# A change to a kernel

A Trainium2 kernel in raw Bass. Each change is traced through the code before it is run; then its result is given, and at the end why.

## The inputs

From the reference program:

~~~python
D_MODEL = 2048
BATCH = 1
SEQ = 256
DEPTH = 2
HEAD_DIM = 128
MIX_WIDTH = 2048
Q_BLOCK = 128
ROPE_THETA = 10000.0
EPS = 1e-6
MASKED = -1e30
FORCED = 1e9
NSA_HEADS = 8
NSA_KV_GROUPS = 2
NSA_CMP_LEN = 32
NSA_CMP_STRIDE = 16
NSA_CMP_HIDDEN = 256
NSA_SEL_LEN = 64
NSA_SEL_TOPN = 16
NSA_WINDOW = 512
DIFF_HEADS = 4
DIFF_QK_DIM = 64
DIFF_V_DIM = 128
DSA_HEADS = 12
DSA_KV_HEADS = 4
IDX_HEADS = 16
IDX_DIM = 64
DSA_TOPK_MAX = 256
MEM_HEADS = 4
MEM_LEN = 256
EVEN_SPLITS = (
    NSA_HEADS * HEAD_DIM,
    6 * NSA_KV_GROUPS * HEAD_DIM,
    NSA_HEADS * 3,
    NSA_HEADS * HEAD_DIM,
    DIFF_HEADS * 2 * DIFF_QK_DIM,
    DIFF_HEADS * 2 * DIFF_QK_DIM,
    DIFF_HEADS * DIFF_V_DIM,
    DIFF_HEADS * DIFF_V_DIM,
    MEM_HEADS * HEAD_DIM,
    MEM_HEADS * HEAD_DIM,
)
EVEN_IN = sum(EVEN_SPLITS)
ODD_IN = sum(ODD_SPLITS)
N_GROUPS = 4
GROUP_WIDTH = D_MODEL // N_GROUPS
HEAD_DIM_2 = 64
N_HEADS = GROUP_WIDTH // HEAD_DIM_2
RET_CHUNK = 128
HGRN_CHUNK = 32
def setup_inputs(seed=0):
    out = dict(first_inputs(seed))
    for name, value in second_inputs(seed + 1).items():
        if name != "x":
            out[name + "_2"] = value
    return out
def setup_inputs(seed=0):
    import zlib
    import numpy as np
    out = dict(_drawn_inputs(seed))
    spreads = {}
    factors = {'mem_norm_gain': 8.0,
     'mem_qk_gain': 6.76,
     'nsa_qk_gain': 4.892,
     'diff_qk_gain': 2.739,
     'diff_lambda': 3.585,
     'diff_subln_gain': 3.161,
     'dsa_qk_gain': 7.308,
     'mlstm_conv_b_2': 17.848,
     'mlstm_i_bias_2': 8.0,
     'rwkv_k_k_2': 64.0,
     'rwkv_ln_b_2': 13.369,
     'norm_post_mix_2': 2.727,
     'norm_post_ffn_2': 3.017,
     'hgrn_lb_logits_2': 4.503,
     'hgrn_norm_w_2': 4.988,
     'mlstm_norm_w_2': 7.411,
     'rwkv_w_up_2': 4.309,
     'rwkv_k_a_2': 4.41,
     'rwkv_ln_w_2': 5.288}
    for name, (base, spread) in spreads.items():
        noise = np.random.default_rng([zlib.crc32(name.encode()), seed]).standard_normal(out[name].shape)
        drawn = base * np.exp(spread * noise) if base else spread * noise
        out[name] = jnp.asarray(drawn.astype(out[name].dtype))
    for name, factor in factors.items():
        out[name] = (out[name] * factor).astype(out[name].dtype)
    return out
~~~

## The kernel

This version passes the check below. Parts that the changes do not touch are left out, as marked.

~~~python
import concourse.bass as bass
from concourse import mybir
from contextlib import ExitStack
from dataclasses import dataclass, field
import math
import numpy as np
F32 = mybir.dt.float32
F32R = mybir.dt.float32r
U32 = mybir.dt.uint32
ALU = mybir.AluOpType
ACT = mybir.ActivationFunctionType
AX = mybir.AxisListType
P = 128
S = 256
T = S // P
D = 2048
KC = D // P
TILE = 512
UNIT = 2
AHEAD = 3
HIGH = AHEAD + 1
RAW = 6
# ... lines 23 to 27 left out
EVEN = dict(a_q=0, a_kv=1024, a_g=2560, a_z=2584, b_q=3608, b_k=4120, b_v=4632, b_z=5144, m_q=5656, m_z=6168)
EVEN_IN = 6680
ODD = dict(c_q=0, c_k=1536, c_v=2048, i_q=2560, i_k=3584, i_w=3648, c_z=3664, m_q=5200, m_z=5712)
# ... lines 31 to 42 left out
LEVELS = 7
# ... lines 44 to 49 left out
RW, HG, ML, RT = 0, 3584, 7680, 11808
# ... lines 51 to 108 left out
def expected_at(marks):
    return max([expected.get((id(sem), value), 0.0) for sem, value in marks], default=0.0)
# ... lines 111 to 115 left out
    def count(self, ins, when=0.0):
# ... lines 117 to 122 left out
class Line(Counter):
# ... lines 124 to 127 left out
    def wait_ge(self, *marks):
        self.clock = max(self.clock, expected_at(marks))
        for sem, value in marks:
            if value > self.passed.get(id(sem), 0):
                self.eng.wait_ge(sem, value)
                self.passed[id(sem)] = value
    def ran(self, ins):
        one = ins.ins
        n = columns(one.ins[0] if isinstance(one, mybir.InstTensorReduce) else one.outs[0])
        self.clock += self.start + self.column * n * (6 if isinstance(one, mybir.InstReciprocal) else 1)
        return ins
    def did(self, ins):
        return self.count(self.ran(ins), self.clock)
# ... lines 141 to 145 left out
    def ran(self, ins):
        one = ins.ins
        n = columns(one.outs[0])
        if one.is_transpose:
            n = max(2 * n, 240)
        else:
            n = n + 32 if one.ins[0].dtype == F32R else max(4 * n + 24, 536)
        self.clock += n / 2400
        return ins
    def did(self, ins):
        return self.count(ins, self.clock + DRAIN)
# ... lines 157 to 159 left out
    def ran(self, ins):
        one = ins.ins
        need = self.SETS.get(one.func, self.table)
        if need != self.table:
            self.table, self.clock = need, self.clock + 1.3
        if len(one.outs) > 1:
            self.clock += 0.19
        return super().ran(ins)
class Powers(Line):
    def ran(self, ins):
        if isinstance(ins.ins, mybir.InstTensorTensor) and ins.ins.op == ALU.pow:
            self.clock += 0.165 * columns(ins.ins.outs[0])
        return super().ran(ins)
# ... lines 173 to 220 left out
class Program:
# ... lines 222 to 235 left out
            self.act = Activations(nc.scalar, sem("act_done"), 0.2, 0.00085)
            self.dve = Line(nc.vector, sem("dve_done"))
# ... lines 238 to 291 left out
    def c(self, name):
        at, w = self.C["offs"][name]
        return self.const[:, at:at + w]
# ... lines 295 to 301 left out
    def ready(self, names, *lines):
# ... lines 303 to 305 left out
    def meet(self):
        lines = (self.pe, self.act, self.dve, self.pool)
        marks = [q.now() for q in lines]
        yield marks
        for q in lines:
            q.wait_ge(*marks)
# ... lines 312 to 340 left out
    def stream_first(self, at):
# ... lines 342 to 344 left out
        marks = [self.load_mark[self.g] if blk.kind == "plain" else self.low_mark[self.g]]
        if u + self.k == 0:
            marks += self.bank_free[blk.banks[self.n]]
        if blk.kind != "plain":
            marks += blk.AT.ready[blk.k0 + u * UNIT + self.k]
        begin = max(self.pe.clock, expected_at(marks))
        return (at > begin + SLACK or self.dve.clock > begin + DVE_LEAD or self.act.clock > begin + ACT_LEAD)
    def add(self, block):
# ... lines 353 to 356 left out
    def tokens(self, name, AT, W, row0, rows, col, width, evac, need=None, scale=None):
        banks = (0, 1) if self.pair == 0 else (2, 3)
        self.pair = 1 - self.pair
        self.add(Block(name, "tokens", self.by_unit(W, row0, rows, col, width), rows // (UNIT * P), width, banks, evac,
                       AT, row0 // P, need, scale))
    def features(self, name, AT, W, col, chunks, evac, bank0=0, scale=None):
        self.pair = 0
        self.add(Block(name, "features", self.by_unit(W, 0, D, col, chunks * P), D // (UNIT * P), chunks * P,
                       tuple(range(bank0, bank0 + chunks)), evac, AT, 0, None, scale))
    def load(self, g):
# ... lines 367 to 377 left out
        self.load_mark[g] = self.loaded[i].count(self.nc.sync.dma_start(dst, blk.src[u]), self.sp.clock + 2.2)
    def split(self, g):
# ... lines 380 to 383 left out
        raw, high = self.raw[g % RAW][:, :, 0:w], self.w_high[g % HIGH][:, :, 0:w]
# ... lines 385 to 387 left out
        self.high_mark[g] = self.high_split.count(act.ran(nc.scalar.activation(high, raw, ACT.Copy)), act.clock)
        self.no_low.append(g)
    def lows(self, least=-1):
        nc, dve = self.nc, self.dve
        while self.no_low:
# ... lines 393 to 396 left out
            raw, high, low = self.raw[g % RAW][:, :, 0:w], self.w_high[g % HIGH][:, :, 0:w], self.w_low[g % RAW][:, :, 0:w]
            dve.wait_ge(self.high_mark[g])
            self.low_mark[g] = self.low_split.count(dve.ran(nc.vector.tensor_tensor(low, raw, high.bitcast(F32), ALU.subtract)), dve.clock)
            self.no_low.pop(0)
    def can_run(self, blk, u):
        if blk.need is not None and blk.need not in self.ended:
# ... lines 403 to 407 left out
        if blk.scale is not None and u == blk.n - 1 and (blk.scale.row_mark if blk.kind == "features" else blk.scale.mark) is None:
# ... lines 409 to 411 left out
        return all(blk.AT.ready[blk.k0 + u * UNIT + c] is not None for c in range(UNIT))
    def fill(self, must):
        for i in range(3):
# ... lines 415 to 417 left out
            if blk.kind != "tokens" or blk.AT.ready[blk.k0 + u * UNIT] is not None:
                continue
            piece = blk.AT.pieces.get(blk.k0 + u * UNIT)
            if piece is not None and piece[0] in self.ended and self.complete(piece[1]):
# ... lines 422 to 429 left out
                self.turn(blk.AT, blk.k0 + u * UNIT, piece[2], free[0])
            return
    def step(self):
# ... lines 433 to 449 left out
        if u == blk.n - 1:
            blk.done.append(blk.evac(n, blk.banks[n], mark))
        return True
    def plain_unit(self, g, blk, u):
        nc, pe = self.nc, self.pe
        wv = self.raw[g % RAW][:, :, :].rearrange("p c n -> p (c n)").rearrange("p (l n) -> p l n", l=4)
        bank = self.ps[blk.banks[0]]
# ... lines 457 to 460 left out
        for l in range(4):
            k = u * 4 + l
            ins = pe.ran(nc.tensor.matmul(bank[0:R2, 0:CMP_HID], blk.AT[:, k, :, :].rearrange("p g c -> p (g c)"), wv[:, l, :],
# ... lines 464 to 466 left out
    def chunk_matmuls(self, g, blk, u, n, c):
        nc, pe, w, b = self.nc, self.pe, blk.width, blk.banks[n]
        high, low = self.w_high[g % HIGH], self.w_low[g % RAW]
# ... lines 470 to 474 left out
        pe.wait_ge(*blk.AT.ready[k])
        for x, y in ((0, 0), (1, 0), (0, 1)):
            wt, xt = (high, low)[y], (blk.AT.high, blk.AT.low)[x]
# ... lines 478 to 489 left out
    def scaled_out(self, dst, rs, pieces=None):
        nc, act = self.nc, self.act
        def evac(n, b, mark):
            d = dst(n)
            act.wait_ge(mark, rs.mark)
            for lo, hi, func in pieces or ((0, d.shape[-1], ACT.Copy),):
                m = act.did(nc.scalar.activation(d[:, lo:hi], self.ps[b][:, lo:hi], func, scale=rs.cols[:, n:n + 1]))
# ... lines 497 to 499 left out
    def features_out(self, dst, rs):
        nc, dve = self.nc, self.dve
        def evac(n, b, mark):
            dve.wait_ge(mark, rs.row_mark)
            m = dve.did(nc.vector.tensor_tensor(dst(n), self.ps[b][:, 0:S], rs.row, ALU.mult))
# ... lines 505 to 507 left out
    def into_x(self, nb, squares=None):
        nc, act, dve = self.nc, self.act, self.dve
        def evac(n, b, mark):
            xv = self.x[:, n, nb * TILE:(nb + 1) * TILE]
            dve.wait_ge(mark)
            m = dve.did(nc.vector.tensor_tensor(xv, xv, self.ps[b][:, :], ALU.add))
            self.bank_free[b] = [m]
            if squares is not None:
                act.wait_ge(m)
                self.add_square(xv, squares[:, n * 4 + nb:n * 4 + nb + 1], self.junk, 0)
            return m
        return evac
    def into_acc(self, nb, first, squares=None):
        nc, act, dve = self.nc, self.act, self.dve
        def evac(n, b, mark):
            av = self.acc_mix[nb][:, n, :]
            if first:
                act.wait_ge(mark)
                m = act.did(nc.scalar.activation(av, self.ps[b][:, :], ACT.Copy))
                self.acc_copied = m
            else:
                dve.wait_ge(mark, self.acc_copied)
                m = dve.did(nc.vector.tensor_tensor(av, av, self.ps[b][:, :], ALU.add))
            self.bank_free[b] = [m]
            if squares is not None:
                act.wait_ge(m)
                self.add_square(av, squares[:, n * 4 + nb:n * 4 + nb + 1], self.junk, 0)
                if n == 1 and nb:
                    self.times_gain(nb - 1)
            return m
        return evac
    def times_gain(self, nb):
        nc, dve = self.nc, self.dve
        dve.wait_ge(self.gain_landed, *self.squared[2 * nb:2 * nb + 2])
        for t in range(T):
            av = self.acc_mix[nb][:, t, :]
            m = dve.did(nc.vector.tensor_tensor(av, av, self.gain_row[:, nb * TILE:(nb + 1) * TILE], ALU.mult))
        return m
    def inv_rms(self, ss, n, eps=EPS):
        nc, dve, pool = self.nc, self.dve, self.pool
        pool.wait_ge(dve.did(nc.vector.tensor_scalar(ss, ss, 1.0 / n, eps, ALU.mult, ALU.add)))
# ... lines 549 to 551 left out
    def add_square(self, src, col, junk, n):
        nc, act = self.nc, self.act
        act.wait_ge(*self.junk_written.get(n, []))
        m = act.did(nc.scalar.activation(junk, src, ACT.Square, accum_out=col))
        self.junk_written[n] = [m]
        self.squared.append(m)
    def rms_of(self, squares, rs):
        nc, dve = self.nc, self.dve
        dve.wait_ge(*self.squared)
        self.squared = []
        dve.seq(nc.vector.tensor_reduce(rs.cols, squares.rearrange("p (t n) -> p t n", t=T), AX.X, ALU.add))
        rs.mark = self.inv_rms(rs.cols, D)
    def spread(self, rs, bank):
        nc, pe, act = self.nc, self.pe, self.act
        pe.wait_ge(rs.mark, *self.bank_free[bank])
        for t in range(T):
            ins = pe.ran(nc.tensor.matmul(self.ps[bank][:, t * P:(t + 1) * P], rs.cols[:, t:t + 1].broadcast_to([P, P]), self.c("ident"),
                                   start=True, stop=True))
        act.wait_ge(pe.did(ins))
        rs.row = self.rs_row[:, :]
        rs.row_mark = act.did(nc.scalar.activation(rs.row, self.ps[bank][:, 0:S], ACT.Copy))
        self.bank_free[bank] = [rs.row_mark]
    def turn(self, AT, c, src, bank, gain=None):
        nc, pe, act, dve = self.nc, self.pe, self.act, self.dve
        ps = self.ps[bank]
        pe.wait_ge(*self.bank_free[bank])
        for j in range(2):
            for t in range(T):
                ins = pe.ran(nc.tensor.transpose(ps[:, (j * T + t) * P:(j * T + t + 1) * P], src(c + j, t), self.c("ident")))
        act.wait_ge(pe.did(ins))
        if gain is None:
            high, low, v = AT.high[:, c:c + 2, :], AT.low[:, c:c + 2, :], ps[:, :].rearrange("p (c s) -> p c s", c=2)
# ... lines 584 to 598 stand in the diff
    def param(self, dram_row, width):
        dst = self.params[:, self.params_at:self.params_at + width]
        self.params_at += width
        self.params_loaded.count(self.nc.scalar.dma_start(dst, dram_row.partition_broadcast(P)))
        return dst
    def start(self):
        nc, A, act = self.nc, self.A, self.act
        self.minus_half = self.stats(32)
        self.coef = self.stats(2)
        self.squares = self.stats(8)
        self.lam = self.stats(4)
        self.lb, self.keep = self.stats(4), self.stats(4)
        self.ends = self.stats(24)
        self.scales = {}
        for n, name in enumerate(("mem", "even", "odd")):
            self.scales[name] = Scale(self.stats(2))
        self.squared, self.junk_written = [], {}
        rows = []
        for i in range(2):
            rows.append((f"norm{i}", A["norm_gain"][i], KC))
        rows.append(("mem", A["mem_norm_gain"], KC))
        for l in range(2):
            rows.append((f"lb{l}", A["hgrn_lb_logits_2"][l], 4))
        rows.append(("v0", A["rwkv_v0_2"][0], 4))
        tiles = [rows]
        for l in range(2):
            rows = []
            for name, n in (("norm_pre_mix_2", KC), ("norm_pre_ffn_2", KC), ("rwkv_mu_2", 14), ("rwkv_w0_2", 4),
                            ("rwkv_a0_2", 4), ("rwkv_k_k_2", 4), ("rwkv_k_a_2", 4), ("rwkv_r_k_2", 4),
                            ("mlstm_conv_b_2", 8)):
                rows.append((f"{name}{l}", A[name][l], n))
            for j in range(4):
                rows.append((f"conv{j}{l}", A["mlstm_conv_w_2"][l, j], 8))
            tiles.append(rows)
        ident_w = self.C["offs"]["ident"][1]
# ... lines 634 to 636 left out
        for k, rows in enumerate(tiles):
            tile, r = self.at(WORK_EVEN + k * P, P), 0
            for name, src, n in rows:
                q, counter = (nc.sync, self.first_loads) if k == 0 else (nc.scalar, self.params_loaded)
                counter.count(q.dma_start(tile[r:r + n, :], src.rearrange("(c p) -> c p", p=P)))
                self.col[name] = self.cols[:, at + r:at + r + n]
                r += n
            self.row_tiles.append((tile, r, at))
# ... lines 645 to 647 left out
        for nb in range(4):
            for t in range(T):
                self.mem_loaded[nb].count(nc.sync.dma_start(self.mem[:, t, nb * TILE:(nb + 1) * TILE],
                                                            A["mem"][0, t * P:(t + 1) * P, nb * TILE:(nb + 1) * TILE]))
    def load_rest(self):
# ... lines 653 to 655 left out
        ident_w = self.C["offs"]["ident"][1]
# ... lines 657 to 670 left out
    def turn_rows(self, k, bank):
# ... lines 672 to 674 left out
        act.wait_ge(pe.did(pe.ran(nc.tensor.transpose(self.ps[bank][:, 0:r], tile[0:r, :], self.c("ident")[0:r, 0:r]))))
        m = act.seq(nc.scalar.activation(self.cols[:, at:at + r], self.ps[bank][:, 0:r], ACT.Copy))
        self.bank_free[bank] = [m]
        return m
    def plan(self):
        A = self.A
# ... lines 681 to 686 left out
        for i in range(2):
            for k, dst in ((0, self.mk[i]), (1, self.memv[i])):
                self.tokens(f"mem{i}.{'kv'[k]}", self.hT_mem, A["mem_w_kv"][i], 0, D, k * 512, 512,
                            self.scaled_out(lambda t, dst=dst: dst[:, t, :], sc["mem"]), scale=sc["mem"])
# ... lines 691 to 693 left out
    def plan_even(self):
        A, E, rs = self.A, EVEN, self.scales["even"]
        W = A["even_w_in"][0]
        pr = self.pr
        def part(name, col, width, pieces=None):
            self.tokens("e." + name, self.hT_even, W, 0, D, col, width,
                        self.scaled_out(lambda t: pr[:, t, col:col + width], rs, pieces), scale=rs)
# ... lines 701 to 711 left out
        for j in range(2):
# ... lines 713 to 715 left out
            self.add(Block(f"cmp{j}", "plain", w1, 8, 256, banks[0:1], self.compressed_out(j), self.blkT[j], 0, f"blk{j}"))
# ... lines 717 to 722 left out
        for k0, cols, name in ((0, [h * HD for h in range(8)], "nsa"), (8, [E["b_q"] + h * HD for h in range(4)], "diff"),
                               (12, [E["m_q"] + h * HD for h in range(4)], "mem0")):
            self.turn_later(self.yT_even, k0, cols, pr, name, "e.m_z")
            for nb in range(4):
                self.tokens(f"e.out_{name}{nb}", self.yT_even, A["w_out"][0], k0 * P, len(cols) * P, nb * TILE, TILE,
                            self.into_x(nb, self.squares if name == "mem0" else None))
    def turn_later(self, AT, k0, cols, pr, name, last):
        for i in range(0, len(cols), 2):
            AT.pieces[k0 + i] = (name, last, lambda k, t: pr[:, t, cols[k - k0]:cols[k - k0] + P])
# ... lines 732 to 739 left out
    def plan_odd(self):
        A, O_, rs = self.A, ODD, self.scales["odd"]
# ... lines 742 to 744 left out
        def part(name, col, width, func=ACT.Copy):
            self.tokens("o." + name, self.hT_odd, W, 0, D, col, width,
                        self.scaled_out(lambda t: po[:, t, col:col + width], rs, ((0, width, func),)), scale=rs)
# ... lines 748 to 758 left out
        for k0, cols, name in ((0, [h * HD for h in range(12)], "dsa"), (12, [O_["m_q"] + h * HD for h in range(4)], "mem1")):
            self.turn_later(self.yT_odd, k0, cols, po, name, "o.m_z")
            for nb in range(4):
                self.tokens(f"o.out_{name}{nb}", self.yT_odd, A["w_out"][1], k0 * P, len(cols) * P, nb * TILE, TILE,
# ... lines 763 to 777 left out
    def first_turns(self):
        nc, A, pe, act, dve, pool = self.nc, self.A, self.pe, self.act, self.dve, self.pool
        self.junk = self.at(WORK_EVEN + 10280, TILE)
# ... lines 781 to 786 left out
        for nb in range(4):
# ... lines 788 to 791 left out
            for c in (4 * nb, 4 * nb + 2):
                self.turn(self.hT_mem, c, lambda k, t: self.mem[:, t, k * P:(k + 1) * P], 4 + c // 2 % 4, self.col["mem"])
            for t in range(T):
                self.add_square(self.mem[:, t, nb * TILE:(nb + 1) * TILE], self.squares[:, t * 4 + nb:t * 4 + nb + 1], self.junk, 0)
# ... lines 796 to 801 left out
        for nb in range(4):
            for c in (4 * nb, 4 * nb + 2):
                self.turn(self.hT_even, c, self.x_chunk, 4 + c // 2 % 4, self.col["norm0"])
                yield
            act.wait_ge(self.scales["mem"].mark)
            for t in range(T):
                self.add_square(self.x[:, t, nb * TILE:(nb + 1) * TILE], self.squares[:, t * 4 + nb:t * 4 + nb + 1], self.junk, 0)
# ... lines 809 to 824 left out
    def turn_x(self, name, rs, AT, gain, spread=False):
        for nb in range(4):
# ... lines 827 to 829 left out
            self.ready([f"{name}{nb}"], self.pe)
            for c in (4 * nb, 4 * nb + 2):
                self.turn(AT, c, self.x_chunk, 4 + c // 2 % 4, gain)
                if nb < 3:
                    yield
        self.rms_of(self.squares, rs)
        yield
        if spread:
            yield
            self.spread(rs, 4)
    def by_head(self, a, d):
        return a.rearrange("p (n d) -> p n d", d=d)
    def prep(self, groups, room, stats):
# ... lines 843 to 847 left out
        for view, heads, d, gain, norm, rope in groups:
            for t in range(T):
                means.append(None)
# ... lines 851 to 856 left out
                dve.wait_ge(act.did(nc.scalar.activation(by_head(buf, d), view(t), ACT.Square, scale=float(d) ** -0.5)))
# ... lines 858 to 865 left out
        for g, (view, heads, d, gain, norm, rope) in enumerate(groups):
# ... lines 867 to 882 left out
            marks = [dve.now()] * T
            for pairs in zip(*todo):
                for t, (o, a, b, op) in enumerate(pairs):
                    dve.wait_ge(marks[t])
                    marks[t] = dve.did(nc.vector.tensor_tensor(o, a, b, op))
                    yield
        dve.wait_ge(*marks)
# ... lines 890 to 913 left out
    def nsa_compress(self):
# ... lines 915 to 919 left out
        for j in range(2):
            yield [*self.bank_free[6]]
            pe.wait_ge(*self.bank_free[6])
            dve.wait_ge(pe.did(pe.ran(nc.tensor.transpose(self.ps[6][:, 0:CMP_LEN], self.pos[j][0:CMP_LEN, :], self.c("ident")[0:CMP_LEN, 0:CMP_LEN]))))
# ... lines 924 to 930 left out
                    ins = pe.ran(nc.tensor.transpose(self.ps[4 + g][:, t * P:(t + 1) * P], pr[:, t, col:col + HD], self.c("ident")))
# ... lines 932 to 940 left out
        for j in range(2):
# ... lines 942 to 946 left out
                ins = pe.ran(nc.tensor.transpose(self.ps[4][:, c * R2:(c + 1) * R2], self.hid[j][0:R2, c * P:(c + 1) * P], self.c("ident")[0:R2, 0:R2]))
# ... lines 948 to 967 left out
            act.wait_ge(pe.did(pe.ran(nc.tensor.transpose(self.ps[6][:, 0:R2], kc[0:R2, :], self.c("ident")[0:R2, 0:R2]))))
# ... lines 969 to 990 left out
                    ins = pe.ran(nc.tensor.transpose(self.ps[4 + c][:, (g * T + t) * P:(g * T + t + 1) * P], pr[:, t, col:col + HD], self.c("ident")))
# ... lines 992 to 998 left out
    def head_norm(self, src, tmp, heads, d, gain, rows=P):
# ... lines 1000 to 1006 left out
    def rope(self, src, dst, heads, d, cos, sin, rows=P):
# ... lines 1008 to 1022 left out
        for i, src in enumerate(sources):
            ins = pe.ran(nc.tensor.transpose(self.ps[6][:, i * P:(i + 1) * P], src, self.c("ident")))
        act.wait_ge(pe.did(ins))
        m = act.did(nc.scalar.activation(dst, self.ps[6][:, 0:len(sources) * P], ACT.Copy))
        self.bank_free[6] = [m]
        return m
    def attention(self, sm, units, stages=()):
# ... lines 1030 to 1041 left out
            ins = pe.ran(nc.tensor.matmul(s["ps"], u["qT"], u["kT"], start=True, stop=True))
            if u.get("mlstm"):
                for c, g in enumerate(u["gates"]):
                    ins = pe.ran(nc.tensor.matmul(self.ps[b][:, S + c * P:S + (c + 1) * P], g.broadcast_to([P, P]), self.c("ident"),
                                           start=True, stop=True))
# ... lines 1047 to 1081 left out
        def weigh_mlstm(i, u, s, k, j):
# ... lines 1083 to 1089 left out
            act.wait_ge(dve.did(nc.vector.tensor_tensor(m, M, u["F"], ALU.add)))
# ... lines 1091 to 1192 left out
    def nsa(self):
# ... lines 1194 to 1203 left out
        turned, first = [self.softmax.qT[:, 0:512], self.softmax.qT[:, 512:1024], self.at(w, 512), self.at(w + 512, 512)], {}
# ... lines 1205 to 1234 left out
    def diff(self):
# ... lines 1236 to 1281 left out
        self.ready(["e.b_z"], dve)
# ... lines 1283 to 1289 left out
    def indexer(self):
# ... lines 1291 to 1303 left out
        self.ready(names, act, dve, pe)
        self.softmax = Softmax(X[:, 5632:6656], X[:, 6656:7680], self.at(w + 2048, 32), X[:, 7680:8192], self.at(w, 1024))
        self.junk = self.at(w + 1024, TILE)
# ... lines 1307 to 1318 left out
        for c in range(8):
# ... lines 1320 to 1325 left out
            for e in range(2):
                for t in range(T):
                    h, half = 2 * c + e, slice(e * HD2, (e + 1) * HD2)
# ... lines 1329 to 1337 left out
                    relued.append(act.did(nc.scalar.activation(r, self.ps[b][:, 0:k], ACT.Relu)))
                    self.bank_free[b] = [relued[n]]
                    dve.wait_ge(relued[n], *added[max(n - 2, 0):n - 1])
                    added.append(dve.did(nc.vector.scalar_tensor_tensor(
                        score[:, t, 0:k], r, po[:, t, O_["i_w"] + h:O_["i_w"] + h + 1], score[:, t, 0:k], ALU.mult, ALU.add)))
# ... lines 1343 to 1345 left out
        for t in range(T):
            s_ = score[:, t, 0:(t + 1) * P]
            dve.did(nc.vector.tensor_tensor(s_, s_, self.causal(t), ALU.subtract))
# ... lines 1349 to 1358 left out
        for t in range(T):
            k = (t + 1) * P
            dve.seq(nc.vector.tensor_scalar(drop[:, t, 0:k], score[:, t, 0:k], -2e38, BIG, ALU.is_gt, ALU.mult))
            dve.seq(nc.vector.tensor_tensor(drop[:, t, 0:k], drop[:, t, 0:k], self.causal(t), ALU.add))
        yield
    def dsa(self):
# ... lines 1365 to 1369 left out
        self.ready(names, act, dve, pe)
# ... lines 1371 to 1385 left out
        def gate(k):
            self.ready([f"o.z{k}"], dve)
            dve.wait_ge(dve.now())
            gated.append(k)
# ... lines 1390 to 1398 left out
        for h in range(12):
# ... lines 1400 to 1404 left out
            for t in range(T):
                at = (h % 2 * T + t) * P
                units.append(dict(group=first, qT=buf[:, at:at + P], dv=HD, keys=(t + 1) * P,
# ... lines 1408 to 1416 left out
    def plan_layer(self, l):
        A = self.A
# ... lines 1419 to 1423 left out
        def rwkv(k):
            self.features(n + "rw" + "rkv"[k], L.hT, W, rw + k * GW, 4, self.features_out(lambda j, k=k: room(M4_AT, 4 * k + j), L.pre), scale=L.pre)
        def hgrn(k, func):
            dst = rows(HG + 2048 + k * 1024)
            self.tokens(n + "hg" + "ig"[k], L.hT, W, 0, D, (6 + k) * GW, GW,
                        self.scaled_out(lambda t, dst=dst: dst[:, t, :], L.pre, ((0, GW, func),)), scale=L.pre)
        for k in range(2):
            self.features(n + "hg" + "qf"[k], L.hT, W, 4 * GW + k * GW, 4, self.features_out(lambda j, k=k: room(HG, 4 * k + j), L.pre), 4 * k, scale=L.pre)
        rwkv(0)
        rwkv(1)
        hgrn(0, ACT.Copy)
        rwkv(2)
        self.features(n + "rwl", L.hT, W, rw + 3 * GW, 2, self.features_out(lambda j: room(M4_AT, 12 + j), L.pre), scale=L.pre)
        hgrn(1, ACT.Sigmoid)
        for k in range(2):
            self.features(n + "ml" + "qk"[k], L.hT, W, (8 + k) * GW, 4, self.features_out(lambda j, k=k: room(ML, 4 * k + j), L.pre), scale=L.pre)
        vo = rows(ML + 2048, 2 * GW + 2 * H2)
        C, Sg = ACT.Copy, ACT.Sigmoid
        for k, (c0, w, pieces) in enumerate(((0, 348, ((0, 348, C),)), (348, 348, ((0, 164, C), (164, 348, Sg))),
                                             (696, 344, ((0, 328, Sg), (328, 344, C))))):
            self.tokens(n + f"mlv{k}", L.hT, W, 0, D, 10 * GW + c0, w,
                        self.scaled_out(lambda t, c0=c0, w=w: vo[:, t, c0:c0 + w], L.pre, pieces), scale=L.pre)
        for k in range(4):
            dst = rows(RT + k * 1024)
            self.tokens(n + "rt" + "qkvg"[k], L.hT, W, 0, D, k * GW, GW,
                        self.scaled_out(lambda t, dst=dst: dst[:, t, :], L.pre, ((0, GW, ACT.Silu if k == 3 else C),)), scale=L.pre)
        self.acc_mix = [rows(HG + 1024 + nb * 1024) for nb in range(3)] + [rows(ACC)]
        self.acc_down = [rows(FF_DOWN + nb * 1024) for nb in range(4)]
        for k, (name, k0, y) in enumerate((("hgrn", 4, HG + 1024), ("rwkv", 12, Y_RW), ("mlstm", 8, ML), ("ret", 0, RT))):
            self.turn_later(L.yT, k0, [h * P for h in range(4)], rows(y), f"{name}{l}", n + "rtg")
            for nb in range(4):
                self.tokens(n + f"out{k}{nb}", L.yT, A["w_out_2"][l], k0 * P, GW, nb * TILE, TILE,
                            self.into_acc(nb, k == 0, self.squares if k == 3 else None), need=f"rwkv{l}" if nb == 3 else None)
        for i in range(D_FF // TILE):
            self.tokens(n + f"gate{i}", L.hT2, A["w_ffn_gate_2"][l], 0, D, i * TILE, TILE, self.gate_out(L, i), scale=L.ffn)
            self.tokens(n + f"up{i}", L.hT2, A["w_ffn_up_2"][l], 0, D, i * TILE, TILE, self.up_out(L, i))
        for nb in range(4):
            self.tokens(n + f"down{nb}", L.actT, A["w_ffn_down_2"][l], 0, D_FF, nb * TILE, TILE, self.down_out(L, nb))
        return L
    def ff_rooms(self, i):
        rows = lambda off: self.at(off, T * TILE).rearrange("p (t n) -> p t n", t=T)
        return rows(FF_GATE), rows((FF_GATE + T * TILE, FF_DOWN)[i % 2])
    def gate_out(self, L, i):
        nc, act = self.nc, self.act
        gate, prod = self.ff_rooms(i)
        def evac(n, b, mark):
            act.wait_ge(mark, L.ffn.mark, *L.product.get((i - 1, n), []))
            L.silu[n] = act.did(nc.scalar.activation(gate[:, n, :], self.ps[b][:, :], ACT.Silu, scale=L.ffn.cols[:, n:n + 1]))
# ... lines 1472 to 1474 left out
    def up_out(self, L, i):
        nc, dve = self.nc, self.dve
        gate, prod = self.ff_rooms(i)
        def evac(n, b, mark):
            dve.wait_ge(mark, L.silu[n], *L.turned.get(i - 2, []))
# ... lines 1480 to 1484 left out
    def products_turned(self, l, L):
        for i in range(D_FF // TILE):
            prod = self.ff_rooms(i)[1]
            yield from self.need(f"{l}.up{i}")
            for c in (4 * i, 4 * i + 2):
# ... lines 1490 to 1492 left out
                self.turn(L.actT, c, lambda k, t: prod[:, t, (k - 4 * i) * P:(k - 4 * i + 1) * P], 4 + c // 2 % 4)
            L.turned[i] = [self.pe.now()]
    def down_out(self, L, nb):
        nc, act, dve = self.nc, self.act, self.dve
        def evac(n, b, mark):
            cut = slice(nb * TILE, (nb + 1) * TILE)
            act.wait_ge(mark, L.ffn.mark, *self.junk_written.get(0, []))
            m = act.did(nc.scalar.activation(self.junk, self.ps[b][:, :], ACT.Square, scale=L.ffn.cols[:, n:n + 1],
                                             accum_out=self.squares[:, n * 4 + nb:n * 4 + nb + 1]))
            self.junk_written[0] = [m]
            self.squared.append(m)
            dve.wait_ge(m, self.gain_landed)
            m2 = dve.did(nc.vector.scalar_tensor_tensor(self.acc_down[nb][:, n, :], self.ps[b][:, :], L.ffn.cols[:, n:n + 1], self.gain_row[:, cut],
                                                        ALU.mult, ALU.mult))
            self.bank_free[b] = [m, m2]
            return m2
        return evac
    def layer_tasks(self, l):
        L, n = self.layers[l], f"{l}."
        yield self.hgrn(l, L)
        yield self.rwkv(l, L)
        yield self.mlstm(l, L)
        yield self.retention(l, L)
        yield self.post_norm(L.post, n + "out3", L.ffn, L.hT2, self.col[f"norm_pre_ffn_2{l}"])
        yield self.then(self.products_turned(l, L), self.before_down(l))
        if l == 0:
            nxt = self.layers[1]
            yield self.post_norm(L.post2, n + "down", nxt.pre, nxt.hT, self.col["norm_pre_mix_21"])
        else:
            yield self.post_norm(L.post2, n + "down")
    def load_gain(self, row, src):
        self.gain_row = row
        self.gain_landed = self.aux_loaded.count(self.nc.scalar.dma_start(row, src.partition_broadcast(P)))
    def before_down(self, l):
        yield
        self.junk = self.X32[:, 0:TILE]
        self.act.wait_ge(*self.layers[l].actT.ready[FF - 1])
        self.load_gain(self.at(FF_GATE, D), self.A["norm_post_ffn_2"][l])
# ... lines 1531 to 1546 stand in the diff
            return m
        if nxt is None:
# ... lines 1549 to 1564 stand in the diff
            if c == KC - 2:
                self.rms_of(self.squares, nxt)
            if c:
                yield
        if nxt is not self.layers[0].ffn and nxt is not self.layers[1].ffn:
            self.spread(nxt, 4)
            yield
    def aux(self, dst, src):
        return self.aux_loaded.count(self.nc.scalar.dma_start(dst, src))
    def cumulate(self, out, src, width):
        nc, dve = self.nc, self.dve
        one = self.c("ones")[:, 0:1].broadcast_to([P, width])
        for k in range(0, src.shape[1], width):
            dve.did(nc.vector.tensor_tensor_scan(out[:, k:k + width], one, src[:, k:k + width], 0.0, ALU.mult, ALU.add))
        dve.wait_ge(dve.now())
    def head_rms_gate(self, y, z, gain, tmp):
        nc, act, dve = self.nc, self.act, self.dve
        heads = lambda a: a.rearrange("p (n d) -> p n d", d=HD2)
        ss = self.ends[:, 0:T * H2]
        act.wait_ge(act.now(), dve.now())
        for t in range(T):
            dve.wait_ge(act.did(nc.scalar.activation(tmp[:, t, :], y[:, t, :], ACT.Square)))
            dve.did(nc.vector.tensor_reduce(ss[:, t * H2:(t + 1) * H2], heads(tmp[:, t, :]), AX.X, ALU.add))
        yield
        dve.wait_ge(dve.now())
        self.inv_rms(ss, HD2)
        marks = []
        for t in range(T):
            marks.append(dve.did(nc.vector.tensor_tensor(
                heads(tmp[:, t, :]), heads(y[:, t, :]), ss[:, t * H2:(t + 1) * H2].unsqueeze(2).broadcast_to([P, H2, HD2]), ALU.mult)))
        yield
        if gain is not None:
            for t in range(T):
                dve.wait_ge(marks[t])
                marks[t] = dve.did(nc.vector.tensor_tensor(tmp[:, t, :], tmp[:, t, :], gain, ALU.mult))
            yield
        for t in range(T):
            dve.wait_ge(marks[t])
# ... lines 1603 to 1605 left out
    def retention(self, l, L):
# ... lines 1607 to 1616 left out
        self.ready(names, pe, act, dve)
        yield from self.meet()
        landed = self.aux(decay, self.A["const_decay"])
        yield from self.prep([(lambda t, a=a: a[:, t, :].rearrange("p (n d) -> p n d", d=HD2), H2, HD2, None, False, True)
                              for a in (q, k)], room, None)
# ... lines 1622 to 1624 left out
        for c in range(2):
            for i, (a, aT) in enumerate(((q, qT), (k, kT))):
# ... lines 1627 to 1629 left out
                for j in range(2):
                    for t in range(T):
                        ins = pe.ran(nc.tensor.transpose(self.ps[b][:, (j * T + t) * P:(j * T + t + 1) * P],
                                                  a[:, t, (2 * c + j) * P:(2 * c + j + 1) * P], self.c("ident")))
                act.wait_ge(pe.did(ins))
                m = act.did(nc.scalar.activation(aT[:, c * 512:(c + 1) * 512], self.ps[b][:, :], ACT.Copy))
# ... lines 1636 to 1641 left out
        self.junk = self.at(S1_AT - TILE, TILE)
        weighed = {}
        for h in range(H2 + 2):
            if h < H2:
                c, half, b = h // 2, slice(h % 2 * HD2, (h % 2 + 1) * HD2), 4 + h % 2
# ... lines 1647 to 1660 left out
            if h >= 2:
# ... lines 1662 to 1669 left out
                weighed[i].append(mp)
                act.wait_ge(mp)
                m = act.did(nc.scalar.activation(q[:, :, i * HD2:(i + 1) * HD2], o[:, 0:2 * HD2].rearrange("p (t d) -> p t d", t=T), ACT.Copy))
# ... lines 1673 to 1677 left out
        self.ready([n + "rtg"], dve)
        yield from self.head_rms_gate(q, g, None, tmp)
        self.ended[f"ret{l}"] = [dve.now()]
    def hgrn(self, l, L):
# ... lines 1682 to 1687 left out
        cum, k, gain, tmp = self.at(W2, n), self.at(W2 + n, n), self.at(W2 + 3 * n, GW), tok(W2)
        E = [self.at(W2 + 2 * n, n), f]
        mixed = [self.at(RW, n), self.at(RW + n, n)]
        acc = [self.at(GT + i * 512, 512) for i in range(3)] + [self.at(RW + 2048, 512)]
# ... lines 1692 to 1698 left out
        self.ready([nm + "hgq", nm + "hgf"], act, dve)
        yield from self.meet()
        landed = self.aux(gain, self.A["hgrn_norm_w_2"][l].partition_broadcast(P))
        over = lambda a: a.unsqueeze(2).broadcast_to([P, 4, S])
        v3 = lambda a: a.rearrange("p (c s) -> p c s", c=4)
        if l == 1:
            act.wait_ge(dve.did(nc.vector.tensor_tensor(lb, self.col["lb1"], self.col["lb0"], ALU.subtract)))
            dve.wait_ge(act.did(nc.scalar.activation(lb, lb, ACT.Sigmoid)))
            dve.seq(nc.vector.tensor_scalar(keep, lb, -1.0, 1.0, ALU.mult, ALU.add))
        E0 = E[0]
        act.did(nc.scalar.activation(k, f, ACT.Sigmoid, scale=-1.0))
# ... lines 1710 to 1712 left out
        act.seq(nc.scalar.activation(E0, E0, ACT.Exp, scale=-1.0))
        act.seq(nc.scalar.activation(E0, E0, ACT.Ln, bias=1.0))
        for a in acc:
# ... lines 1716 to 1719 left out
        if l == 0:
            dve.seq(nc.vector.scalar_tensor_tensor(f, f, 0.0, E0, ALU.min, ALU.subtract))
        else:
# ... lines 1723 to 1728 left out
            dve.wait_ge(act.did(nc.scalar.activation(kd, kd, ACT.Exp, scale=-1.0)))
            dve.seq(nc.vector.tensor_tensor(v3(kd), v3(kd), over(lb), ALU.mult))
            dve.seq(nc.vector.tensor_tensor(qd, qd, kd, ALU.add))
# ... lines 1732 to 1734 left out
            dve.seq(nc.vector.tensor_tensor(f, qd, E0, ALU.subtract))
# ... lines 1736 to 1743 left out
        heads = [(h // 2, slice((h % 2) * HD2, (h % 2 + 1) * HD2)) for h in range(H2)]
        exps, scaled, multiplied = {}, {}, {}
        def exponents(lev):
# ... lines 1747 to 1750 left out
            act.wait_ge(pool.did(nc.gpsimd.tensor_tensor(blk(Eb), blk(cum), blk(cum)[:, :, B - 1:B].broadcast_to([P, n // (2 * B), 2 * B]),
                                                         ALU.subtract)))
            act.seq(nc.scalar.activation(Eb, Eb, ACT.Abs))
            exps[lev] = act.did(nc.scalar.activation(Eb, Eb, ACT.Exp, scale=-1.0))
        def scale(lev):
# ... lines 1756 to 1774 left out
        def merge(lev, mask):
            m = mask.bitcast(U32).unsqueeze(1).broadcast_to([P, 4, P])
            for g in range(4):
                dve.wait_ge(multiplied[lev, g])
                self.bank_free[4 + g] = [dve.did(nc.vector.copy_predicated(
                    acc[g].rearrange("p (i s) -> p i s", i=4), m, self.ps[4 + g][:, :].rearrange("p (i s) -> p i s", i=4)))]
# ... lines 1781 to 1784 left out
        merge(-1, self.c("ident"))
        yield
        dve.wait_ge(landed)
        for lev in range(LEVELS):
            scale(lev)
# ... lines 1790 to 1800 left out
        dve.did(nc.vector.tensor_tensor(E3[:, :, 0:P], c3[:, :, P - 1:P].broadcast_to([P, 4, P]), c3[:, :, 0:P], ALU.subtract))
# ... lines 1802 to 1842 left out
    def mlstm(self, l, L):
# ... lines 1844 to 1846 left out
        src = self.at(ML, 8 * S).rearrange("p (c s) -> p c s", c=8)
# ... lines 1848 to 1851 left out
        gain, tmp = self.at(W2 + 2656, GW), self.at(W2 + 3168, T * GW).rearrange("p (t n) -> p t n", t=T)
# ... lines 1853 to 1859 left out
        marks = {}
        for d in range(4):
            for c in range(8):
# ... lines 1863 to 1866 left out
                dve.wait_ge(marks[c])
# ... lines 1868 to 1878 left out
        act.wait_ge(dve.seq(nc.vector.tensor_tensor(lf, raw[:, :, H2:2 * H2], row(self.fb[l]), ALU.add)))
        act.seq(nc.scalar.activation(G, lf, ACT.Abs))
        act.seq(nc.scalar.activation(G, G, ACT.Exp, scale=-1.0))
        dve.wait_ge(act.did(nc.scalar.activation(G, G, ACT.Ln, bias=1.0)))
# ... lines 1883 to 1892 left out
        self.bank_free[4] = [m]
# ... lines 1894 to 1910 left out
    def rwkv(self, l, L):
# ... lines 1912 to 1942 left out
        for name, c0, c1 in (("rwr", 0, 4), ("rwk", 4, 8), ("rwv", 8, 12), ("rwl", 12, 14)):
            yield from self.need(nm + name)
            self.ready([nm + name], act, dve)
            marks = [act.did(nc.scalar.activation(new[:, c, :], raw[:, c, :], ACT.Copy, scale=rest_mu[:, c:c + 1])) for c in range(c0, c1)]
            for c in range(c0, c1):
                dve.wait_ge(marks[c - c0])
# ... lines 1949 to 2044 left out
        self.bank_free[4] = [m]
# ... lines 2046 to 2050 left out
                ins = pe.ran(nc.tensor.transpose(self.ps[b][:, c * P:(c + 1) * P], c4(v)[:, c, t * P:(t + 1) * P], self.c("ident")))
# ... lines 2052 to 2060 left out
        cut = dve.seq(nc.vector.tensor_tensor(L4, L4, ends[:, 0, :].unsqueeze(2).broadcast_to([P, 8, P]), ALU.subtract))
# ... lines 2062 to 2067 left out
        act.wait_ge(cut, pe.now())
# ... lines 2069 to 2071 left out
        before = act.did(nc.scalar.activation(shifted, shifted, ACT.Exp, scale=-DECAY_SCALE))
# ... lines 2073 to 2095 left out
        for j in range(2):
# ... lines 2097 to 2106 left out
                pe.ran(nc.tensor.transpose(self.ps[7][:, 2 * c * P:(2 * c + 1) * P], tile(a, 2 * j + c, 0), self.c("ident")))
                ins = pe.ran(nc.tensor.transpose(self.ps[7][:, (2 * c + 1) * P:(2 * c + 2) * P], tile(k, 2 * j + c, 0), self.c("ident")))
            act.wait_ge(pe.did(ins))
            turned = act.did(nc.scalar.activation(bk, self.ps[7][:, :], ACT.Copy))
# ... lines 2111 to 2143 left out
            for lev in range(1, LEVELS):
                o = 0 if lev % 2 else 2
                copied = {}
# ... lines 2147 to 2157 left out
                for grp in range(2):
                    for pr_ in range(2):
                        b = 4 + (2 - o if grp == 0 else o) + pr_
                        yield [copied[grp], *self.bank_free[b]]
                        pe.wait_ge(copied[grp], *self.bank_free[b])
# ... lines 2163 to 2171 left out
                        lo = P if lev == LEVELS - 1 else 0
# ... lines 2173 to 2176 left out
            for t in range(T):
# ... lines 2178 to 2210 left out
                if t == 0:
                    yield [turned, *self.bank_free[7]]
                    pe.wait_ge(turned, *self.bank_free[7])
# ... lines 2214 to 2282 left out
def kernel(**inputs):
# ... lines 2284 to 2291 left out
    for name, a in [(n, inputs[n]) for n in _INS] + list(tables.items()):
        a = _np.ascontiguousarray(a)
        arrays[f"in_{name}_dram"] = a
        A[name] = nc.dram_tensor(f"in_{name}_dram", a.shape, _mybir.dt.from_np(a.dtype), kind="ExternalInput").ap()
# ... lines 2296 to 2299 left out
~~~

## The check

Each version is built for the chip and then run in the instruction-level simulator with its race detector on. The run must end, and the outputs must be finite and agree with the reference within bounds. A version can fail by a data race, a semaphore race, a deadlock, NaN or inf, wrong values, a read of memory that it has not written, or a refusal by the build. The simulator fills memory that was never written with NaN and refuses most reads of bytes that still belong to an earlier tile. The race detector takes semaphore waits and drains, with what follows from them, as order. Queue order serves between TensorE's matmuls and transposes, except in the row-tile case below; on another engine it does not order a compute instruction's write after an earlier compute instruction's read, whatever the distance. It also counts as data races, when nothing orders them, two engines on one PSUM bank and 32-partition quadrant, reads included; two matmuls from different row tiles of one tiling mode into one bank and quadrant; and two Pool instructions in which different Q7 cores both read or both write the same 16 partitions, the cores being counted from each operand's start partition. A wait on an engine's compute instruction covers its earlier compute instructions. Most reads of SBUF or PSUM bytes last written under another tensor's name are refused, padding included.

## Change 1, to the kernel above

~~~diff
--- before.py
+++ after.py
@@ -584,15 +584,16 @@
             dve.wait_ge(act.did(nc.scalar.activation(high, v, ACT.Copy)))
             m = dve.did(nc.vector.tensor_tensor(low, v, high.bitcast(F32), ALU.subtract))
         else:
+            copied = [act.did(nc.scalar.activation(AT.high[:, c + j, :], ps[:, j * S:(j + 1) * S], ACT.Copy,
+                                                   scale=gain[:, c + j:c + j + 1])) for j in range(2)]
             for j in range(2):
-                m = act.did(nc.scalar.activation(AT.high[:, c + j, :], ps[:, j * S:(j + 1) * S], ACT.Copy,
-                                                 scale=gain[:, c + j:c + j + 1]))
-            dve.wait_ge(m)
-            for j in range(2):
+                dve.wait_ge(copied[j])
                 m = dve.did(nc.vector.scalar_tensor_tensor(
                     AT.low[:, c + j, :], ps[:, j * S:(j + 1) * S], gain[:, c + j:c + j + 1],
                     AT.high[:, c + j, :].bitcast(F32), ALU.mult, ALU.subtract))
-        AT.ready[c] = AT.ready[c + 1] = [m]
+                AT.ready[c + j] = [m]
+        if gain is None:
+            AT.ready[c] = AT.ready[c + 1] = [m]
         self.bank_free[bank] = [m]
     def x_chunk(self, c, t):
         return self.x[:, t, c * P:(c + 1) * P]
@@ -1531,16 +1532,14 @@
     def post_norm(self, rs, name, nxt=None, AT=None, gain=None):
         nc, pe, act, dve = self.nc, self.pe, self.act, self.dve
         yield from self.need(*[f"{name}{nb}" for nb in range(4)])
-        if "out" in name:
-            self.times_gain(3)
         self.rms_of(self.squares, rs)
         dve.wait_ge(dve.now())
         acc = self.acc_mix if "out" in name else self.acc_down
-        def update(nb):
-            cut = slice(nb * TILE, (nb + 1) * TILE)
+        def update(nb, lo=0, hi=TILE):
+            cut = slice(nb * TILE + lo, nb * TILE + hi)
             for t in range(T):
                 xv = self.x[:, t, cut]
-                m = dve.did(nc.vector.scalar_tensor_tensor(xv, acc[nb][:, t, :], rs.cols[:, t:t + 1], xv, ALU.mult, ALU.add))
+                m = dve.did(nc.vector.scalar_tensor_tensor(xv, acc[nb][:, t, lo:hi], rs.cols[:, t:t + 1], xv, ALU.mult, ALU.add))
                 if nxt is None:
                     self.sp.wait_ge(m)
                     self.outs.count(nc.sync.dma_start(self.out_dram[0, t * P:(t + 1) * P, cut], xv))
@@ -1549,16 +1548,21 @@
             for nb in range(4):
                 update(nb)
             return
-        marks = {0: update(0)}
+        marks = {}
+        marks[0] = update(0, 0, 2 * P)
         for c in range(0, KC, 2):
             nb = c // 4
-            yield [marks[nb]]
-            pe.wait_ge(marks[nb])
+            yield [marks[c]]
+            pe.wait_ge(marks[c])
             self.turn(AT, c, self.x_chunk, 4 + c // 2 % 4, gain)
+            if c == 0:
+                marks[2] = update(0, 2 * P, TILE)
+                if "out" in name:
+                    self.times_gain(3)
             if c % 4 == 0 and nb < 3:
-                marks[nb + 1] = update(nb + 1)
+                marks[c + 4] = marks[c + 6] = update(nb + 1)
             if c % 4 == 2:
-                act.wait_ge(marks[nb])
+                act.wait_ge(marks[c])
                 for t in range(T):
                     cut = slice(nb * TILE, (nb + 1) * TILE)
                     self.add_square(self.x[:, t, cut], self.squares[:, t * 4 + nb:t * 4 + nb + 1], acc[nb][:, t, :], 1 + t)
~~~

### Trace

1. Hunks in order.
- Hunk 1, `turn` with a gain: the two ACT copies go into a list `copied`, DVE waits for `copied[j]` one at a time, and `AT.ready[c + j]` is set per chunk. It touches PSUM `ps[bank]`, `AT.high`, `AT.low` and the ACT and DVE semaphores.
- Hunk 2, `post_norm`: `times_gain(3)` is removed from before `rms_of`, and `update` gains column bounds. It touches `x`, `acc[nb]`, `gain_row`.
- Hunk 3, the loop: `marks` is keyed by chunk, `update(0)` is split into two halves, and `times_gain(3)` is issued after the first turn.

2. Hunk 1, layout. The transposes write `ps[:, (j * T + t) * P:(j * T + t + 1) * P]` with T = 2 and P = 128.
- j=0 covers columns 0 to 255 and j=1 covers columns 256 to 511.
- The elements are fp32, so 512 columns are 2048 bytes, which is one PSUM bank per partition. The other branch views the whole of `ps[:, :]` as two chunks of 256, which agrees.
- All 128 partitions are used, so both halves lie in the same bank and in all four quadrants.

3. Hunk 1, order for the first call, c=0, with a bank from 4 to 7.
- ACT waits for `pe.did(ins)`, the last transpose. ACT then issues copy 0, which reads `ps[:, 0:256]` and raises act_done to some value a. Copy 1 reads `ps[:, 256:512]` and raises it to a+1.
- `copied` is [a, a+1]. DVE does `dve.wait_ge(copied[0])`, so it needs act_done >= a.
- Its `scalar_tensor_tensor` for j=0 then reads `ps[:, 0:256]`.

Question: does anything hold that read until copy 1 has ended? The before version did `dve.wait_ge(m)`, where m was the mark of the second copy, so both ACT reads were complete. Now the wait for a+1 stands only in front of the second DVE instruction. ACT copy 1 has no wait on DVE either.
So the DVE read for j=0 and the ACT read for j=1 are unordered, on one bank and the same quadrants. The Trainium skill's PSUM page states that ScalarE and VectorE reading one bank × quadrant together raise a collision, disjoint columns included, and return wrong data. The check counts such reads as a data race.

4. Could an older wait supply the order? `Line.wait_ge` only drops waits already passed, and a+1 is a new value at this point. DVE therefore cannot have passed it through any earlier mark. The PE mark precedes both ACT copies. Nothing closes the suspicion.
For a middle trip, c=6, and the last, c=14, the code is the same with other banks. Every `turn` with a gain has the conflict, beginning with the `hT_mem` turns in `first_turns`, which pass `self.col["mem"]`.

5. Hunk 1, remaining parts.
- The j=1 DVE instruction waits for a+1, and `self.bank_free[bank] = [m]` names that DVE mark, so the next transposes into the bank follow both engines.
- `AT.ready[c]` gets the first DVE mark, which follows copy 0, and `AT.ready[c + 1]` gets the second. A matmul on chunk c therefore reads finished `high` and `low`.
- With `gain is None` the old assignment remains.

6. Hunk 2, `times_gain(3)` after `rms_of`. It waits for `self.gain_landed, *self.squared[6:8]`, and `rms_of` has set `self.squared = []`, so only the gain mark is left.
Is the ACT square of `acc_mix[3]` still ordered before the in-place multiply? `rms_of` did `dve.wait_ge(*self.squared)` with every square in the list, ahead on the same queue, so that read has finished. The DVE add into `acc_mix[3]` precedes the square through `act.wait_ge(m)`. This is closed by the wait in `rms_of`.

7. The scaled `acc_mix[3]` is read by `update(3)`, also on DVE. The old `dve.wait_ge(dve.now())` covered that write and now comes before it.
Does another chain cover it?
- `times_gain(3)` is issued at c=0, before `update(1)`, whose mark is `marks[4]`.
- At c=4 `pe.wait_ge(marks[4])` covers the earlier DVE instructions. The transposes follow, then `act.wait_ge(pe.did(ins))`, the copies, and `dve.wait_ge(copied[j])`.
- `update(3)` is issued at c=8, after that DVE wait.

The write is ordered before the read. The squares keep their meaning as well, since they were taken before the gain in both versions.

8. Hunk 3, keys.
- c=0 sets `marks[0]` beforehand, then `marks[2]`, `marks[4]` and `marks[6]`.
- c=4 sets 8 and 10, and c=8 sets 12 and 14. At c=12 `nb < 3` is false.
- Every even c from 0 to 14 has a key before its `yield [marks[c]]`.

9. Split of `update(0)`. The first half writes `x[:, t, 0:256]`, and the turn at c=0 reads chunks 0 and 1, which are those columns. The second half writes 256 to 511, disjoint from what PE is reading, and the turn at c=2 waits for `marks[2]`.
The squares at c=2 read `x[:, t, 0:512]` and use `acc[0][:, t, :]` as junk. `act.wait_ge(marks[2])` covers both halves because a DVE mark covers the earlier ones. For the final path with `nxt is None`, lo and hi keep their defaults, so the slices match the old ones.

10. Weighing. The moved gain and the split update hold by the waits traced in steps 6 to 9. The early wait in `turn` leaves a DVE read of one half of a PSUM bank beside an ACT read of the other half. That happens on every gained turn, first while the memory tokens are being turned, with no ordering on any schedule. The operand kinds are unchanged, so no build refusal precedes it in the printed lines. The forecast is a data race, reported as a PSUM bank conflict between ACT and DVE.

Verdict before the run: it fails with a data race (chance of passing: 3 in 100).

### Result

The version failed with a data race.

~~~text
PsumBankConflict: PSUM bank conflict (core 0): DVE READ(bank4) and the earlier Activation READ(bank4) both use PSUM bank 4, partitions 0-31, and nothing orders them: the earlier instruction is Activation instruction #54 and engine DVE is only synchronized with Activation instructions through #53.
Prior Instruction I-169 : ACT Activation out=[dt.float32r@y_high_76_set+256:[[4096, 128], [1, 256]]] in=[dt.float32@bank4_set+256:[[512, 128], [1, 256]], 0, dt.float32@param_cols_52_set+33:[[272, 128], [1, 1]], 0] func=ActivationFunctionType.Copy  update:S[act_done]++1
Current Instruction I-171 : DVE TensorScalarPtr wait:S[act_done]>=2 out=[dt.float32r@y_low_77_set:[[4096, 128], [1, 256]]] in=[dt.float32@bank4_set:[[512, 128], [1, 256]], dt.float32@param_cols_52_set+32:[[272, 128], [1, 1]], dt.float32@y_high_76_set:[[4096, 128], [1, 256]]] op0=AluOpType.mult reverse0=False op1=AluOpType.subtract reverse1=False apply_transpose=False is_tensor_scalar_addr=False is_scalar_tensor_tensor=True is_tensor_tensor_scan=False negate_second_output=False  update:S[dve_done]++1
~~~

## Trying a fix

Step 3 found it: DVE I-171 reads columns 0 to 255 of bank 4 after waiting for act_done>=2, the mark of Activation instruction #53, while I-169, instruction #54, reads columns 256 to 511 of the same bank. The DVE read has to wait for copied[1].

~~~diff
--- before.py
+++ after.py
@@ -588,5 +588,5 @@
                                                    scale=gain[:, c + j:c + j + 1])) for j in range(2)]
             for j in range(2):
-                dve.wait_ge(copied[j])
+                dve.wait_ge(copied[1])
                 m = dve.did(nc.vector.scalar_tensor_tensor(
                     AT.low[:, c + j, :], ps[:, j * S:(j + 1) * S], gain[:, c + j:c + j + 1],
~~~

Waiting for copied[1] puts both ACT reads of the bank before either DVE read, and bank_free[bank] still names the last DVE mark. The separate ready marks remain, and each follows both copies. No new semaphore or space is used, and DVE waits only on ACT work already issued. The remaining risk is a fault hidden behind this one in post_norm, whose moved gain multiply and split update hold by steps 6 to 9. Chance of passing: 88 in 100.

The patched version passed the check.

The run confirms that waiting for the second copy's mark before either subtraction cures the race, though the patched version was not run on a chip. It gives up the overlap of the first subtraction with the second copy. The separate `AT.ready` marks, the split `update` and the later `times_gain(3)` stay, and passed together; no run tested one of them alone. The branch without a gain already waits for its one copy, so it needs no mending.

## Why change 1 failed

Two engines may not use one PSUM bank in the same 32-partition quadrant without an order between them, even where both only read and their columns are disjoint. The check's text says so, and the Trainium skill's PSUM page measured ScalarE reads against VectorE reads: error 1004 on every execute, mostly with wrong data. Before the change, `dve.wait_ge(m)` on the second copy's mark protected these lines. A chip would be harmed wherever the two reads overlap.

The trace in hindsight. Step 3 decided it and holds. Step 4 puts the first such turn in the memory tokens; the gain column's `+32` fits, as two rows of 16 come before `mem` in `start`, but parts of `first_turns` and the start of `at` are left out, so that is likely rather than shown. Steps 6 to 9 hold on a recount: `squared[6:8]` for nb = 3, `update(3)` issued at c = 8, and a key for every even c from 0 to 14. The failing run stopped too early to test them; the patched version keeps both the late `times_gain(3)` and the split `update`, and passed.

To carry over. When a wait for several ScalarE reads of PSUM is split per piece so that VectorE starts earlier, check whether the pieces share a bank and quadrant; disjoint columns do not help. Where they do, each VectorE access has to be ordered against every ScalarE read of that bank and quadrant, most simply by a wait for the last of them. Otherwise the pieces need different banks or different quadrants.
